# A change to a kernel

A Trainium2 kernel in raw Bass. Each change is traced through the code before it is run; then its result is given, and at the end why.

## The inputs

From the reference program:

~~~python
D_MODEL = 1024
BATCH = 1
SEQ = 512
DEPTH = 2
N_MIXERS = 2
EPS = 1e-6
LRU_WIDTH = 1280
LRU_BLOCKS = 10
LRU_BLOCK_W = LRU_WIDTH // LRU_BLOCKS
LRU_CONV = 4
LRU_C = 8.0
N_HEADS = 16
HEAD_DIM = 64
N_KV = 4
GROUP = N_HEADS // N_KV
N_BRANCH = 3
CMP_BLOCK = 32
CMP_STRIDE = 16
CMP_HIDDEN = 256
SEL_BLOCK = 64
N_SELECT = 8
WINDOW = 512
Q_BLOCK = 64
FORCED_BONUS = 1e4
NEG = -1e30
Q_COLS = N_HEADS * HEAD_DIM
KV_COLS = 2 * N_KV * HEAD_DIM
NSA_IN = Q_COLS + N_BRANCH * KV_COLS + N_BRANCH * N_HEADS
D_FF = 3072
FFN_CONV = 3
GRID_W = 64
Q_BLOCK_2 = 128
N_BRANCHES = 4
BRANCH_WIDTH = 256
A_Q_HEADS = 4
A_KV_HEADS = 2
A_HEAD_DIM = 64
ROPE_THETA = 10000.0
SSM_HEADS = 4
SSM_HEAD_DIM = 64
SSM_GROUPS = 2
SSM_STATE = 128
SSM_CONV = 5
SSM_CHUNK = 128
DIFF_HEADS = 4
DIFF_QK_DIM = 32
DIFF_V_DIM = 64
REL_BUCKETS = 32
REL_MAX_DIST = 128
SGU_GROUPS = 4
SGU_GROUP_DIM = 64
SGU_CHUNK = 128
N_EXPERTS = 16
EC_CAPACITY = 2
D_FF_EXPERT = 1024
PLE_DIM = 256
IN_WIDTH = sum(IN_SIZES)
def setup_inputs(seed=0):
    out = dict(first_inputs(seed))
    for name, value in second_inputs(seed + 1).items():
        if name != "x":
            out[name + "_2"] = value
    return out
def setup_inputs(seed=0):
    import zlib
    import numpy as np
    out = dict(_drawn_inputs(seed))
    spreads = {}
    factors = {'nsa_cmp_b1': 4.101,
     'g_qnorm_2': 8.0,
     'g_knorm_2': 8.0,
     'conv_b_2': 2.722,
     'd_skip_2': 4.017,
     'lambda_q2_2': 3.868,
     'lambda_k2_2': 5.006,
     'g_sgu_2': 2.762,
     'b_spatial_2': 2.82,
     'g_ple_2': 4.461}
    for name, (base, spread) in spreads.items():
        noise = np.random.default_rng([zlib.crc32(name.encode()), seed]).standard_normal(out[name].shape)
        drawn = base * np.exp(spread * noise) if base else spread * noise
        out[name] = __import__('jax').numpy.asarray(drawn.astype(out[name].dtype))
    for name, factor in factors.items():
        out[name] = (out[name] * factor).astype(out[name].dtype)
    return out
~~~

## The kernel

This version passes the check below. Parts that the changes do not touch are left out, as marked.

~~~python
from contextlib import ExitStack, contextmanager
import numpy as np
import concourse.bass as bass
from concourse import mybir
F32 = mybir.dt.float32
U32 = mybir.dt.uint32
F32R = mybir.dt.float32r
ALU = mybir.AluOpType
ACT = mybir.ActivationFunctionType
X = mybir.AxisListType.X
P = 128
TOK = 512
# ... lines 13 to 24 left out
HEADS, KV, GROUP, HD = 16, 4, 4, 64
CMP, STRIDE, CMP_HID = 32, 16, 256
# ... lines 27 to 33 left out
BUCKETS = 32
EXPERTS = 16
# ... lines 36 to 51 left out
    at, out = 0, {}
# ... lines 53 to 56 left out
def const_tables():
    p = np.arange(P)[:, None]
    eye = np.eye(P)
    tables = {
# ... lines 61 to 64 left out
        "half": (p // 64 == np.arange(2)[None, :]) / 64.0,
# ... lines 66 to 69 left out
        "tok": np.tile(np.arange(TOK, dtype=float), (P, 1)),
# ... lines 71 to 83 left out
    tok = np.arange(TOK)
    d = np.arange(P) % 64
    freq = np.float32(10000.0) ** (-np.arange(0, 32, 2, dtype=np.float32) / np.float32(32))
    pos = np.where((d < 32)[:, None], (tok // 64)[None, :], (tok % 64)[None, :]).astype(np.float32)
# ... lines 88 to 93 left out
    at, cols, parts = 0, {}, []
# ... lines 95 to 100 left out
def bucket_table():
    rel = np.arange(-(TOK - 1), TOK)
    half, exact = BUCKETS // 2, BUCKETS // 4
    r = np.abs(rel)
    large = exact + (np.log(np.maximum(r, 1).astype(np.float32) / exact) / np.float32(np.log(128 / exact))
                     * (half - exact)).astype(np.int32)
    b = np.where(rel > 0, half, 0) + np.where(r < exact, r, np.minimum(large, half - 1))
# ... lines 108 to 110 left out
class Weights:
    def __init__(self, source, first, slots, width, ring=None):
        self.ring = ring or list(range(first, first + slots))
        self.source, self.slots, self.width = source, len(self.ring), width
        self.units = source.shape[0]
        self.before = []
# ... lines 117 to 136 left out
def build(nc, io):
# ... lines 138 to 142 left out
    def sbuf(name, shape, dt=F32, parts=False):
# ... lines 144 to 146 left out
        return whole.enter_context(nc.sbuf_tensor(name, shape, dt))
    XT = sbuf("XT", [P, KD, TOK])
    HT = sbuf("HT", [P, KD, TOK], parts=True)
# ... lines 150 to 155 left out
    PS = whole.enter_context(nc.psum_tensor("PS", [P, 8, TOK], F32))
    def par(name, i=0, n=1):
        at, _ = pcol[name]
        return PAR[:, bass.ds(at + i, n)]
    def cst(name, a=0, n=None):
        at, w = ccol[name]
        n = w - a if n is None else n
        return CST[:, at + a:at + a + n]
# ... lines 164 to 169 left out
    def bank(b, a=0, n=TOK):
        return PS[:, b, a:a + n]
# ... lines 172 to 176 left out
    def stage(names):
        names = names.split()
        stack = ExitStack()
        last["n"] += 1
        sems = [stack.enter_context(nc.semaphore(f"st{last['n']}_{n}")) for n in names]
        s = dict(zip(names, sems))
        with nc.Block() as block:
            old = last["sems"]
            if old:
                @block.gpsimd
                def _(pool):
                    for x in old:
                        pool.sem_clear(x)
            yield block, s
        if last["stack"]:
            last["stack"].close()
        last["sems"], last["stack"] = sems, stack
# ... lines 194 to 201 left out
    def stream(sp, w, used):
        with sp.Fori(1, w.units // w.slots) as i:
            for j in range(w.slots):
                sp.wait_ge(used, (i - 1) * w.slots + j + 1)
# ... lines 206 to 211 left out
    def split_act(act, s, highs):
        for k in range(KD):
            act.wait_ge(s["normed"], k + 1)
            high_part(highs[k], HT[:, k]).then_inc(s["x_high"], 1)
# ... lines 216 to 227 left out
    def norm_dve(dve, s, gain, at=0, out=HT, highs=None, lows=None, while_root=None):
# ... lines 229 to 235 left out
        for k in range(KD):
            nc.vector.scalar_tensor_tensor(out=out[:, k], in0=XT[:, k], scalar=par(gain, at + k), in1=wk(9),
                                           op0=ALU.mult, op1=ALU.mult).then_inc(s["normed"], 1)
            if highs and k:
                dve.wait_ge(s["x_high"], k)
                low_part(lows[k - 1], HT[:, k - 1], highs[k - 1]).then_inc(s["x_low"], 1)
        if highs:
            dve.wait_ge(s["x_high"], KD)
            low_part(lows[KD - 1], HT[:, KD - 1], highs[KD - 1]).then_inc(s["x_low"], 1)
    DEFER = " squared paired summed mean deviation inverse x_high x_high_act x_low w_high w_split"
    BY_DVE = 6
    def defer_act(act, s, gain, at, highs, first, second):
        first()
        for k in range(BY_DVE, KD):
            nc.scalar.activation(r(highs[k]), XT[:, k], ACT.Copy, scale=par(gain, at + k)).then_inc(s["x_high_act"], 1)
# ... lines 251 to 262 left out
    def defer_dve(dve, s, gain, at, highs, lows, first, second):
        for k in range(BY_DVE):
            nc.vector.tensor_scalar(r(highs[k]), XT[:, k], par(gain, at + k), None, ALU.mult).then_inc(s["x_high"], 1)
        first()
        for k in range(KD):
# ... lines 268 to 270 left out
            nc.vector.scalar_tensor_tensor(out=r(lows[k]), in0=XT[:, k], scalar=par(gain, at + k),
                                           in1=r(highs[k]).bitcast(F32), op0=ALU.mult, op1=ALU.subtract).then_inc(s["x_low"], 1)
# ... lines 273 to 292 left out
    def r(ap):
        return bass.AP(tensor=rounded[ap.tensor.name], offset=ap.offset, ap=ap.ap)
    def high_part(out, x):
        return nc.scalar.activation(r(out), x, ACT.Copy)
    def low_part(out, x, high):
        return nc.vector.tensor_tensor(r(out), x, r(high).bitcast(F32), ALU.subtract)
# ... lines 299 to 302 left out
    def split_weights(pool, s, w, high, used, width=None):
        width = w.width if width is None else width
        def trip(i):
            for j in range(w.slots):
                arrived(pool, w, j, i)
                u = i * w.slots + j
                if not isinstance(i, int) or u >= 2:
                    pool.wait_ge(used, u - 1)
# ... lines 311 to 315 left out
                nc.gpsimd.tensor_tensor(r(x), x, r(h).bitcast(F32), ALU.subtract).then_inc(s["w_split"], 1)
# ... lines 317 to 319 left out
    def weight_high(act, s, w, u, j, trip, high, used, width=None):
        width = w.width if width is None else width
        arrived(act, w, j, trip)
        if not isinstance(u, int) or u >= 2:
            act.wait_ge(used, u - 1)
# ... lines 325 to 330 left out
    def in_unit(w, j, b, high, xs, k0=0, ready=None):
        for k, (x_high, x_low) in enumerate(xs):
            if ready:
                ready(k)
            at = slice((k0 + k) * P, (k0 + k + 1) * P)
            mm = three(bank(b), high[j % 2][:, at], slot(w, j)[:, at], x_high, x_low, k == 0, k == len(xs) - 1)
        return mm
    def first_units(pe, s, high, low, banks, highs, lows):
        tile = lambda k: slice(k * P, (k + 1) * P)
# ... lines 340 to 361 left out
    def out_stage(w, src, following):
# ... lines 363 to 365 left out
        with stage("used x_first highs lows banked added") as (block, s):
# ... lines 367 to 379 left out
            def _(sp):
# ... lines 381 to 383 left out
                if trips < 4:
                    for u in range(w.slots, w.units):
                        sp.wait_ge(s["used"], u - w.slots + 1)
                        sp.dma_start(slot(w, u % w.slots), w.source[u]).then_inc(filled[w.ring[u % w.slots]], 16)
                else:
                    stream(sp, w, s["used"])
            @block.tensor
            def _(pe):
                tile = lambda m: slice(m * P, (m + 1) * P)
                def unit(i, j, u):
                    final = isinstance(u, int) and u == w.units - 1
                    if isinstance(u, int) and u == 0:
# ... lines 396 to 405 left out
                        mm.then_inc(s["used"], 1)
# ... lines 407 to 412 left out
                    if not final:
                        mm.then_inc(s["used"], 1)
                every_unit(pe, unit)
            @block.scalar
            def _(act):
                def unit(i, j, u):
                    arrived(act, w, j, i)
                    if not isinstance(u, int) or u >= 2:
                        act.wait_ge(s["used"], u - 1)
# ... lines 422 to 426 left out
            def _(dve):
# ... lines 428 to 437 left out
                for m in range(KD):
                    dve.wait_ge(s["banked"], m + 1)
                    nc.vector.tensor_tensor(XT[:, m], XT[:, m], bank(m), ALU.add).then_inc(s["added"], 1)
# ... lines 441 to 460 left out
    XH, XL = [wk(k) for k in range(KD)], [HT[:, k] for k in range(KD)]
# ... lines 462 to 465 left out
    with stage("x0 x1 x2 x3 par1 par2 const1 const2 multiplied gates x_copied conv root2 gated dve_step" + NORM
# ... lines 467 to 504 left out
        def _(pe):
            pe.wait_ge(s["const1"], 16)
            norm_pe(pe, s)
            def heads(b, q, k):
                at = slice(k * P, (k + 1) * P)
# ... lines 510 to 512 left out
            def tails(b, q, k):
                at = slice(k * P, (k + 1) * P)
# ... lines 515 to 556 left out
        def _(act):
# ... lines 558 to 577 left out
            def copy(n):
# ... lines 579 to 581 left out
                nc.scalar.activation(XB[n % 2][:, LRU_K - 1:], bank(n % 2), ACT.Copy).then_inc(s["x_copied"], 1)
# ... lines 583 to 589 left out
            def tanh(n):
                j = n % 2
                act.wait_ge(s["r_i"], 2 * n + 2)
                nc.scalar.activation(SS[j], RG[j], ACT.Tanh, scale=SM[:, n:n + 1]).then_inc(s["s_a"], 1)
            def decays(n):
                j = n % 2
                nc.scalar.activation(AA[j], RG[j], ACT.Exp, scale=SM[:, n + 16:n + 17]).then_inc(s["s_a"], 1)
# ... lines 597 to 636 left out
        def _(dve):
# ... lines 638 to 660 left out
            for k in range(KD):
                v.scalar_tensor_tensor(out=HT[:, k], in0=XT[:, k], scalar=par("lru_g", k), in1=wk(9),
                                       op0=ALU.mult, op1=ALU.mult).then_inc(s["normed"], 1)
            w_low(1)
            for k in range(KD):
                dve.wait_ge(s["x_high"], k + 1)
                low_part(XL[k], HT[:, k], XH[k]).then_inc(s["x_low"], 1)
# ... lines 668 to 726 left out
    def ffn(l, following):
# ... lines 728 to 730 left out
        XH, XL = [wk(k) for k in range(KD)], [HT[:, k] for k in range(KD)]
        SQ, R = [ar(16 + k) for k in range(KD)], wk(9)
        w = ff_in[l]
        with stage("used a_scaled conv gelu gated dve_step padded" + DEFER) as (block, s):
            @block.sync
            def _(sp):
                prefetch(sp, ff_out[l])
                stream(sp, w, s["used"])
            @block.tensor
            def _(pe):
                def pair(i, j, peeled=False):
# ... lines 742 to 745 left out
                    in_unit(w, 2 * j, j, WH, list(zip(XH, XL))).then_inc(s["used"], 1)
# ... lines 747 to 749 left out
                    in_unit(w, 2 * j + 1, 2 + j, WH, list(zip(XH, XL))).then_inc(s["used"], 1)
                for mm in first_units(pe, s, WH, [slot(w, u) for u in range(2)], (0, 2), XH, XL):
                    mm.then_inc(s["used"], 1)
# ... lines 753 to 758 left out
            def _(act):
                high = lambda u, j, i: weight_high(act, s, w, u, j, i, WH, s["used"])
# ... lines 761 to 782 left out
            def _(dve):
# ... lines 784 to 792 left out
                def unit(i, j, ahead=True):
                    n = i * 2 + j
                    cw = lambda k: par("ffn_cw", (l * FF_N + n) * FF_K + k)
                    dve.wait_ge(s["used"], 2 * n + 1)
# ... lines 797 to 807 left out
                    dve.wait_ge(s["used"], 2 * n + 2)
# ... lines 809 to 819 left out
    ATT = " scored maxed exped weighed turned copied summed_v dve_step"
    SB = [wk(2 * b, 2).rearrange("p (m n) -> p m n", m=2) for b in range(3)]
    PT = [wk(6 + 2 * b, 2).rearrange("p (m n) -> p m n", m=2) for b in range(2)]
    NM, RS, RC, CO = ([SM[:, at + 2 * b:at + 2 * b + 2] for b in range(3)]
                      for at in (480, 488, 496, 504))
    class Item:
        def __init__(self, scores, bias, weigh, values, outs, scale=None):
            self.scores, self.bias, self.weigh, self.values, self.outs = scores, bias, weigh, values, outs
            self.scale = scale
    def att_pe(pe, s, items):
# ... lines 830 to 839 left out
        def turn(n):
# ... lines 841 to 846 left out
            mm.then_inc(s["turned"], 1)
# ... lines 848 to 864 left out
    def att_act(act, s, items):
        maps = len(items[0].values)
        def exps(n):
            if items[n].bias is None:
                act.wait_ge(s["maxed"], n + 1)
                if n >= 3:
                    act.wait_ge(s["turned"], n - 2)
            else:
                act.wait_ge(s["maxed"], 2 * (n + 1))
            for m in range(2):
                buf = SB[n % 3][:, m]
                if items[n].bias is None:
                    ins = nc.scalar.activation(buf, bank(2 * (n % 2) + m), ACT.Exp, bias=NM[n % 3][:, m:m + 1],
                                               scale=items[n].scale[:, m:m + 1], accum_out=RS[n % 3][:, m:m + 1])
                else:
                    ins = nc.scalar.activation(buf, buf, ACT.Exp, bias=NM[n % 3][:, m:m + 1], scale=-1.0,
                                               accum_out=RS[n % 3][:, m:m + 1])
                ins.then_inc(s["exped"], 1)
        def copy(n):
            act.wait_ge(s["turned"], n + 1)
            if n >= 2:
                act.wait_ge(s["summed_v"], n - 1)
            nc.scalar.activation(PT[n % 2][:, 0:maps], PS[:, 6:6 + maps], ACT.Copy).then_inc(s["copied"], 1)
# ... lines 888 to 892 left out
    def att_dve(dve, s, step, items):
        def shift(n):
            dve.wait_ge(s["scored"], n + 1)
            if items[n].bias is None:
                step(nc.vector.tensor_reduce(NM[n % 3], PS[:, 2 * (n % 2):2 * (n % 2) + 2], X, ALU.max, negate=True))
                nc.vector.tensor_tensor(NM[n % 3], NM[n % 3], items[n].scale, ALU.mult).then_inc(s["maxed"], 1)
                return
            if n >= 3:
                dve.wait_ge(s["turned"], n - 2)
# ... lines 902 to 920 left out
    XH, XL = [wk(k) for k in range(KD)], [HT[:, k] for k in range(KD)]
# ... lines 922 to 925 left out
    with stage("in_proj free v_feat v_turned g_w g_high g_low g_in g_feat g_turned w2 v_out gates gates_seen" + DEFER) as (block, s):
# ... lines 927 to 936 left out
        def _(pe):
# ... lines 938 to 956 left out
            for k in range(KD):
                cols = slice(k * 48, (k + 1) * 48)
# ... lines 959 to 967 left out
        def _(act):
# ... lines 969 to 982 left out
            for u in range(4):
                act.wait_ge(s["v_turned"], u + 1)
                nc.scalar.activation(VT[:, :, u * P:(u + 1) * P], bank(4 + u % 2).rearrange("p (t c) -> p t c", t=TT),
                                     ACT.Copy).then_inc(s["v_out"], 1)
# ... lines 987 to 1020 left out
    HID = wk(8, 1).rearrange("p (v h q g c) -> p v h q g c", v=2, h=2, q=2, g=2)
    KC = SM[:, 192:192 + 2 * SC_W].rearrange("p (h c) -> p h c", h=2)
    VC = wk(17, 2).rearrange("p (t c) -> p t c", t=TT)
    with stage("used blocks hidden turned act_in padded k_in v_in k_out v_out") as (block, s):
        @block.sync
        def _(sp):
            prefetch(sp, nsa_w1)
            prefetch(sp, nsa_out)
            stream(sp, nsa_w1, s["used"])
        @block.vector
        def _(dve):
            for v in range(2):
                for h in range(2):
                    for q in range(2):
                        rows = slice(64 * q, 64 * q + 64)
                        for a in range(2):
                            for odd in range(2):
                                src = ar(8 + 2 * v + h)[rows].rearrange("p (c l o) -> p o l c", l=STRIDE // 2, o=2)
                                at, _ = pcol["cmp_pos"]
                                first = at + v * CMP + a * STRIDE
                                pos = PAR[rows, first + odd:first + STRIDE:2].unsqueeze(2).to_broadcast([64, STRIDE // 2, N_CMP])
                                nc.vector.tensor_tensor(BLK[64 * odd:64 * odd + 64, v, a * 8:a * 8 + 8, q, h, :],
                                                        src[:, odd, :, a:a + N_CMP], pos, ALU.add).then_inc(s["blocks"], 1)
            nc.vector.memset(HID, 0.0).then_inc(s["padded"], 1)
# ... lines 1045 to 1052 left out
            for t in range(TT):
                rows = slice(SC_W * t, SC_W * (t + 1))
                nc.vector.tensor_copy(VC[rows, t], bank(2, 0, KV * HD)[rows]).then_inc(s["v_out"], 1)
        @block.tensor
        def _(pe):
            for v in range(2):
                pe.wait_ge(s["blocks"], 16 * v + 16)
                for u in range(4):
# ... lines 1061 to 1066 left out
                    mm.then_inc(s["used"], 1)
            for v in range(2):
                pe.wait_ge(s["hidden"], v + 1)
# ... lines 1070 to 1072 left out
                mm.then_inc(s["turned"], 1)
            pe.wait_ge(s["act_in"], 4)
            for q in range(2):
                for h in range(2):
                    mm = nc.tensor.matmul(bank(q, 0, 2 * SC_W), W2[:, h * P:(h + 1) * P],
                                          HID[:, 0, h, q].rearrange("p g c -> p (g c)"), start=(h == 0), stop=(h == 1))
            mm.then_inc(s["k_in"], 1)
            for g in range(KV):
                for t in range(TT):
                    for h in range(2):
                        mm = nc.tensor.matmul(bank(2, g * HD, HD)[SC_W * t:SC_W * (t + 1)], HID[:, 1, h, g % 2, g // 2],
# ... lines 1084 to 1086 left out
        def _(act):
            act.wait_ge(s["padded"], 1)
            for v in range(2):
                act.wait_ge(s["used"], 4 * (v + 1))
                nc.scalar.activation(HBLK[v], bank(v, 0, CMP_HID)[0:ROWS], ACT.Copy).then_inc(s["hidden"], 1)
            for v in range(2):
                act.wait_ge(s["turned"], v + 1)
                for h in range(2):
                    nc.scalar.activation(HID[:, v, h].rearrange("p q g c -> p (q g) c")[:, :, 0:N_CMP],
# ... lines 1096 to 1102 left out
    with stage("scored maxed exped weighed turned copied summed_v biased o_copied dve_step") as (block, s):
        halves = [slice(0, 64), slice(64, 128)]
# ... lines 1105 to 1119 left out
        def _(pe):
# ... lines 1121 to 1136 left out
            def turn(n):
# ... lines 1138 to 1147 left out
                mm.then_inc(s["turned"], 1)
# ... lines 1149 to 1180 left out
        def _(act):
            def exps(n):
                c, compressed, t, br = place(n)
                act.wait_ge(s["maxed"], counted(n))
                if compressed:
                    buf = SB[n % 3][:, :, 0:P]
                    nc.scalar.activation(buf, buf, ACT.Exp, scale=-1.0).then_inc(s["exped"], 1)
                    return
                for m in range(2):
                    buf = SB[n % 3][:, m, 0:P * (t + 1)]
                    nc.scalar.activation(buf, buf, ACT.Exp, bias=NM[n % 3][:, m:m + 1], scale=-1.0,
                                         accum_out=RS[n % 3][:, m:m + 1]).then_inc(s["exped"], 1)
            def copy(n):
                c, compressed, t, br = place(n)
                act.wait_ge(s["turned"], n + 1)
                if n >= 2:
                    act.wait_ge(s["summed_v"], n - 1)
                if compressed:
                    nc.scalar.activation(PT[n % 2][:, 0, 0:2 * P], bank(6, 0, 2 * P), ACT.Copy).then_inc(s["copied"], 1)
                else:
                    w = P * (t + 1)
                    nc.scalar.activation(PT[n % 2][:, :, 0:w], PS[:, 6:8, 0:w], ACT.Copy).then_inc(s["copied"], 1)
            def output(c):
                act.wait_ge(s["summed_v"], STEP * (c + 1))
                nc.scalar.activation(HT[:, c], bank(4 + c % 2), ACT.Copy).then_inc(s["o_copied"], 1)
# ... lines 1206 to 1214 left out
        def _(dve):
            v = nc.vector
            step = Steps(dve, s["dve_step"])
            def shift(n):
                c, compressed, t, br = place(n)
                dve.wait_ge(s["scored"], n + 1)
                if n >= 3:
                    dve.wait_ge(s["turned"], n - 2)
                if compressed:
# ... lines 1224 to 1230 left out
                    v.tensor_tensor(x, x, NMC.unsqueeze(3).to_broadcast([P, 2, TT, SC_W]), ALU.subtract).then_inc(s["maxed"], 1)
# ... lines 1232 to 1239 left out
            def weigh(n):
                c, compressed, t, br = place(n)
                dve.wait_ge(s["exped"], counted(n))
                if compressed:
                    first = 2 * GROUP * (c // GROUP) + c % GROUP
                    gates = GT.rearrange("p t c -> p c t")[:, first:first + GROUP + 1:GROUP, :]
# ... lines 1246 to 1262 left out
    out_stage(nsa_out, lambda k: HT[:, bass.ds(k, 1)].rearrange("p a t -> p (a t)") if not isinstance(k, int) else HT[:, k],
# ... lines 1264 to 1296 left out
    def mix_project(l):
# ... lines 1298 to 1301 left out
        XH, XL = [wk(k) for k in range(KD)], [HT[:, k] for k in range(KD)]
# ... lines 1303 to 1315 left out
        sems = ("in_proj free kq_free dt_w dt_high dt_low dt_in dt_rows dt_turned da_ready da_turned e_ready a_ready e_out sums steps_t "
                "steps_out conv silu x_t x_scaled kq_squared k_summed k_mean k_root kq_turned sin k_ready q_summed q_mean q_root rq "
                "v_turned v_out ws bs u_gelu g_squares g_mean g_root g_inverse g_normed mixed done gate_z lam_in lam_sum lam_exp "
                "lam_ready dve_step")
        with stage(sems + DEFER) as (block, s):
# ... lines 1321 to 1329 left out
            def _(pe):
                xs = list(zip(XH, XL))
                def project(n):
# ... lines 1333 to 1338 left out
                    for k in range(KD):
                        at = slice(k * P, (k + 1) * P)
# ... lines 1341 to 1350 left out
                def turn_x(c):
                    pe.wait_ge(s["silu"], c + 1)
# ... lines 1353 to 1360 left out
                for k, (high, low) in enumerate(xs):
                    cols = slice(k * 8, (k + 1) * 8)
# ... lines 1363 to 1400 left out
                for t in range(TT):
                    at = slice(t * P, (t + 1) * P)
                    nc.tensor.matmul(bank(6, t * 4, 4), VAR[:, at], cst("eps"), start=(t == 0), stop=False, skip_group_check=True)
                    for c in range(2):
                        mm = nc.tensor.matmul(bank(6, t * 4 + 2 * c, 2), SQ_KQ[1 + c][:, at], cst("half"), start=False, stop=True,
# ... lines 1406 to 1441 left out
            def _(act):
# ... lines 1443 to 1447 left out
                def silu(i):
                    act.wait_ge(s["conv"], i + 1)
                    nc.scalar.activation(ar(SX + i), ar(SX + i), ACT.Silu, bias=par("ssm_cb", l * 6 + i)).then_inc(s["silu"], 1)
                def evict_kq(i):
# ... lines 1452 to 1454 left out
                    nc.scalar.activation(ar(KQ[i]), bank(n % 4), ACT.Copy, scale=par("q_g" if i else "k_g", l)).then_inc(s["kq_free"], 1)
# ... lines 1456 to 1462 left out
                def copy_v(v, at, col):
                    act.wait_ge(s["v_turned"], v + 1)
                    nc.scalar.activation(VM[:, :, col:col + P], by_tile(bank(at)), ACT.Copy).then_inc(s["v_out"], 1)
# ... lines 1466 to 1476 left out
                silu(0)
                high(6)
                silu(1)
                silu(2)
# ... lines 1481 to 1487 left out
                silu(3)
                evict_kq(0)
                high(9)
                silu(4)
                evict_kq(1)
                high(10)
                silu(5)
# ... lines 1495 to 1528 left out
            def _(dve):
# ... lines 1530 to 1534 left out
                def evict(name, out, scale=None):
                    n = unit[name]
                    dve.wait_ge(s["in_proj"], n + 1)
                    if scale is None:
                        v.tensor_tensor(out, bank(n % 4), R, ALU.mult).then_inc(s["free"], 1)
                    else:
                        v.scalar_tensor_tensor(out=out, in0=bank(n % 4), scalar=scale, in1=R, op0=ALU.mult,
                                               op1=ALU.mult).then_inc(s["free"], 1)
                def conv(i):
# ... lines 1544 to 1547 left out
                    for k in (0, 1, 3, 4):
                        by = k - mid
                        to, of = (slice(-by, TOK), slice(0, TOK + by)) if by < 0 else (slice(0, TOK - by), slice(by, TOK))
# ... lines 1551 to 1600 left out
                step(v.tensor_tensor(LAM[:, 2:3], LAM[:, 0:1], LAM[:, 1:2], ALU.subtract))
# ... lines 1602 to 1679 left out
    def grouped(l):
        with stage("bias o_out" + ATT) as (block, s):
            items = []
            for c in range(2):
                for t in range(TT):
# ... lines 1685 to 1687 left out
                    halves = [slice(0, 64), slice(64, 128)]
# ... lines 1689 to 1699 left out
            def _(act):
                att_act(act, s, items)
                act.wait_ge(s["summed_v"], len(items))
                for c in range(2):
                    nc.scalar.activation(wk(BR + c), bank(4 + c), ACT.Copy).then_inc(s["o_out"], 1)
# ... lines 1705 to 1708 left out
    def ssm_scan(l):
# ... lines 1710 to 1714 left out
        with stage("rows_in masked g_in exped weighted y_in dve_step gated squared summed mean root inverse normed x_normed") as (block, s):
# ... lines 1716 to 1774 left out
            def _(dve):
# ... lines 1776 to 1788 left out
                def x_normed(k):
                    v.scalar_tensor_tensor(out=HT[:, k], in0=XT[:, k], scalar=par("mix_g", l * KD + k), in1=wk(9),
# ... lines 1791 to 1817 left out
    def differential(l):
        lam_init = 0.8 - 0.6 * float(np.exp(-0.3 * l))
        with stage("o_done" + ATT + HEAD_NORM) as (block, s):
            items = []
            for c in range(2):
                for hh in range(2):
                    h = 2 * c + hh
                    for t in range(TT):
                        bias = BIAS[:, h, 3 * P - P * t:3 * P - P * t + TOK]
                        def weigh(step, p, rc, co):
                            step(nc.vector.tensor_tensor(co[:, 1:2], rc[:, 1:2], LAM[:, 3:4], ALU.mult))
                            step(nc.vector.tensor_scalar(p[:, 1], p[:, 1], co[:, 1:2], None, ALU.mult))
                            return [nc.vector.scalar_tensor_tensor(out=p[:, 0], in0=p[:, 0], scalar=rc[:, 0:1], in1=p[:, 1],
                                                                   op0=ALU.mult, op1=ALU.subtract)]
                        at = lambda m: slice(64 * hh + 32 * m, 64 * hh + 32 * m + 32)
# ... lines 1833 to 1857 left out
    def merge(l):
        w = branch[l]
        SG, PR = [wk(j) for j in range(4)], [wk(4 + j) for j in range(4)]
        WH = [RING[:, 6], RING[:, 7]]
        X = [HT[:, k] for k in range(KD)] + [wk(BR + k) for k in range(2 * NB)]
        XH = [ar(8 + k) for k in range(KD + 2 * NB)]
        with stage("gates_in gates free dve_step" + SPLIT) as (block, s):
# ... lines 1865 to 1880 left out
            def _(act):
# ... lines 1882 to 1886 left out
                def unit(i, j, ahead=True):
# ... lines 1888 to 1892 left out
                    nc.scalar.activation(SG[j], bank(j), ACT.Sigmoid).then_inc(s["gates"], 1)
# ... lines 1894 to 1899 left out
            def _(dve):
# ... lines 1901 to 1909 left out
                def unit(i, j, ahead=True):
# ... lines 1911 to 1914 left out
                    v.tensor_tensor(PR[j], SG[j], bank(4 + j), ALU.mult).then_inc(s["free"], 1)
# ... lines 1916 to 1936 left out
    def hot_places(i, parity):
        out = HOTS[parity].rearrange("p t (e c) -> p t e c", e=2)
        places = PLACES[:, :, bass.ds(i * 2, 2)].unsqueeze(3).to_broadcast([P, TT, 2, CAP])
        return nc.vector.tensor_tensor(out, cst("place").unsqueeze(1).unsqueeze(1).to_broadcast([P, TT, 2, CAP]), places,
                                       ALU.is_equal)
    def route(l, pw):
# ... lines 1943 to 1949 left out
        with stage("w_in scaled squared paired logits_in logits_out logits_t summed mean root act_exp aff_ready aff_t tok_t tok_out "
                   "picked places_t hots dve_step") as (block, s):
# ... lines 1952 to 1960 left out
            def _(pe):
                pe.wait_ge(s["w_in"], 16)
                for k in range(KD):
                    pe.wait_ge(s["scaled"], k + 1)
                    mm = nc.tensor.matmul(bank(0)[0:EXPERTS], WR[:, k * EXPERTS:(k + 1) * EXPERTS], HT[:, k],
                                          start=(k == 0), stop=(k == KD - 1))
                mm.then_inc(s["logits_in"], 1)
                pe.wait_ge(s["paired"], 6)
                for t in range(TT):
                    for k in (0, 4):
                        mm = nc.tensor.matmul(bank(7, t, 1), SQ[k][:, t * P:(t + 1) * P], cst("ones", 0, 1),
                                              start=(k == 0), stop=(k == 4))
                mm.then_inc(s["summed"], 1)
                pe.wait_ge(s["logits_out"], 1)
                for t in range(TT):
                    mm = nc.tensor.transpose(bank(1, t * EXPERTS, EXPERTS), LT[:, t * P:(t + 1) * P],
                                             cst("ident")[0:EXPERTS, 0:EXPERTS])
                mm.then_inc(s["logits_t"], 1)
                pe.wait_ge(s["aff_ready"], 1)
                for t in range(TT):
                    mm = nc.tensor.transpose(bank(0, t * P, P)[0:EXPERTS], AF[:, t], cst("ident"))
                mm.then_inc(s["aff_t"], 1)
                for t in range(TT):
                    for half in range(2):
                        n = 2 * t + half
                        if n >= 4:
                            pe.wait_ge(s["tok_out"], n - 3)
                        for k in range(4):
                            mm = nc.tensor.transpose(bank(2 + n % 4, k * P, P), HT[:, 4 * half + k, t * P:(t + 1) * P], cst("ident"))
                        mm.then_inc(s["tok_t"], 1)
                pe.wait_ge(s["picked"], 1)
                for t in range(TT):
                    mm = nc.tensor.transpose(bank(6, t * EXPERTS, EXPERTS), PL[:, t * P:(t + 1) * P],
                                             cst("ident")[0:EXPERTS, 0:EXPERTS])
                mm.then_inc(s["places_t"], 1)
            @block.scalar
            def _(act):
                for k in range(KD):
                    nc.scalar.activation(SQ[k], XT[:, k], ACT.Square).then_inc(s["squared"], 1)
                act.wait_ge(s["logits_in"], 1)
                nc.scalar.activation(LT, bank(0)[0:EXPERTS], ACT.Copy).then_inc(s["logits_out"], 1)
                act.wait_ge(s["mean"], 1)
                nc.scalar.activation(R4, R4, ACT.Sqrt).then_inc(s["root"], 1)
                nc.scalar.preload_act_table(ACT.Exp)
                act.wait_ge(s["dve_step"], 3)
                for t in range(TT):
                    nc.scalar.activation(AF[:, t], bank(1, t * EXPERTS, EXPERTS), ACT.Exp, bias=MXR[:, t:t + 1],
                                         scale=R4[:, t:t + 1], accum_out=SU[:, t:t + 1]).then_inc(s["act_exp"], 1)
                for n in range(8):
                    act.wait_ge(s["tok_t"], n + 1)
                    nc.scalar.activation(HN[:, n // 2, (n % 2) * TOK:(n % 2 + 1) * TOK], bank(2 + n % 4), ACT.Copy,
                                         scale=R4[:, n // 2:n // 2 + 1]).then_inc(s["tok_out"], 1)
            @block.vector
            def _(dve):
                v = nc.vector
                step = Steps(dve, s["dve_step"])
                for k in range(KD):
                    v.tensor_scalar(HT[:, k], XT[:, k], par("moe_g", l * KD + k), None, ALU.mult).then_inc(s["scaled"], 1)
                defer_sums(dve, s, SQ)
                dve.wait_ge(s["summed"], 1)
                v.tensor_scalar(R4, bank(7, 0, TT), 1.0 / D, EPS, ALU.mult, ALU.add).then_inc(s["mean"], 1)
                dve.wait_ge(s["logits_t"], 1)
                step(v.tensor_reduce(MX, logits(), X, ALU.max, negate=True))
                dve.wait_ge(s["root"], 1)
                step(v.reciprocal(R4, R4))
                step(v.tensor_tensor(MXR, MX, R4, ALU.mult))
                dve.wait_ge(s["act_exp"], TT)
                step(v.reciprocal(SU, SU))
                v.tensor_tensor(AF, AF, SU.unsqueeze(2).to_broadcast([P, TT, EXPERTS]), ALU.mult).then_inc(s["aff_ready"], 1)
                step(v.tensor_copy(AFID[:, :, 0:1], cst("tok_p").unsqueeze(2)))
                dve.wait_ge(s["aff_t"], 1)
                step(v.tensor_copy(AT, bank(0)[0:EXPERTS]))
                for r in range(CAP // 8):
                    best = VALS[:, r * 8:(r + 1) * 8]
                    step(v.max(best, AT))
                    step(v.match_replace(AT, best, AT, -1.0))
                step(v.tensor_scalar(AT, AT, 0.0, None, ALU.is_lt))
                step(v.tensor_tensor_scan(PL, cst("ones")[0:EXPERTS, 0:1].to_broadcast([EXPERTS, TOK]), AT, 0.0, ALU.mult, ALU.add))
                v.tensor_tensor(PL, PL, AT, ALU.mult).then_inc(s["picked"], 1)
                dve.wait_ge(s["places_t"], 1)
                step(v.tensor_copy(PLACES, bank(6, 0, TT * EXPERTS).rearrange("p (t e) -> p t e", t=TT)))
                hot_places(0, 0).then_inc(s["hots"], 1)
    def experts(l):
        PAIRS = EXPERTS // 2
        UN = 3 * KD
# ... lines 2046 to 2058 stand in the diff
                    sp.wait_ge(s["used"], n - MOE_R + 1)
                    sp.dma_start(moe_slot(q), io["moe"][l, bass.ds(n, 1)].rearrange("a p n -> p (a n)")
                                 ).then_inc(moe_filled[q % MOE_R], 16)
                with sp.Fori(0, PAIRS - 1) as i:
                    for q in range(UN):
                        load(i * UN + (q + MOE_R), q)
                for q in range(UN - MOE_R):
                    load((PAIRS - 1) * UN + q + MOE_R, q)
                sp.wait_ge(s["used"], PAIRS * UN - MOE_R + 5)
                prefetch(sp, ple_w[l])
            @block.tensor
            def _(pe):
                def token_step(i, parity, k):
                    if k == 0:
                        pe.wait_ge(s["hots"], i)
                    for t in range(TT):
                        mm = nc.tensor.matmul(bank(k // 4, (k % 4) * P, P), HN[:, t, k * P:(k + 1) * P],
                                              HOTS[parity][:, t], start=(t == 0), stop=(t == TT - 1))
                    if k == KD - 1:
                        mm.then_inc(s["x_in"], 1)
                def first_tokens(n):
                    for k in (2 * n, 2 * n + 1):
                        for t in range(TT):
                            mm = nc.tensor.matmul(bank(4 + n, (k % 2) * P, P), HN[:, t, k * P:(k + 1) * P],
                                                  HOTS[0][:, t], start=(t == 0), stop=(t == TT - 1))
                    mm.then_inc(s["first_in"], 1)
                def matrix_step(i, first, b, rows, k):
                    q = first + k
                    pe.wait_ge(moe_filled[q % MOE_R], before + i * (16 * UN // MOE_R) + 16 * (q // MOE_R + 1))
                    w = moe_slot(q)
                    for half in range(2):
                        for e in range(2):
                            mm = nc.tensor.matmul(bank(b + half)[e * CAP:(e + 1) * CAP], rows[:, k, e * CAP:(e + 1) * CAP],
                                                  w[:, e * D + half * TOK:e * D + (half + 1) * TOK],
                                                  start=(k == 0), stop=(k == KD - 1))
# ... lines 2094 to 2105 stand in the diff
                                              start=(t == 0), stop=(t == TT - 1))
                    mm.then_inc(s["sel_in"], 1)
                def pair(i, parity, first=False, final=False):
                    if first:
                        for n in range(2):
                            first_tokens(n)
                    else:
                        pe.wait_ge(s["x_out"], i)
                    for k in range(KD):
                        if first and k % 2 == 0:
                            pe.wait_ge(s["first_out"], k // 2 + 1)
                        matrix_step(i, 0, 0, XE[parity], k)
                        if first and k in (1, 3):
                            first_tokens(2 + k // 2)
                        if not first and k >= 2:
                            back_step(i - 1, k - 2)
                    for k in range(KD):
                        matrix_step(i, KD, 2, XE[parity], k)
                        if not first and k < 2:
                            back_step(i - 1, KD - 2 + k)
                        if not final and k >= 2 and k < 7:
                            if k == 2:
                                pe.wait_ge(s["silu"], i + 1)
                            token_step(i + 1, 1 - parity, k - 2)
                    if not final:
                        token_step(i + 1, 1 - parity, 5)
                        token_step(i + 1, 1 - parity, 6)
                    if not first:
                        pe.wait_ge(s["added"], i * KD)
                    for k in range(KD):
                        pe.wait_ge(s["hidden"], i * 2 + k // 4 + 1)
                        mm = nc.tensor.transpose(bank(6 + k // 4, (k % 4) * P, P), HID[:, k // 4, (k % 4) * P:(k % 4 + 1) * P],
                                                 cst("ident"))
                    mm.then_inc(s["turned"], 1)
                    if not final:
                        token_step(i + 1, 1 - parity, 7)
                    pe.wait_ge(s["h_out"], i + 1)
                    for k in range(KD):
                        matrix_step(i, 2 * KD, 4, HI, k)
                        if k == 1:
                            select(parity)
                pair(0, 0, first=True)
                with pe.Fori(0, PAIRS // 2 - 1) as i2:
                    pair(i2 * 2 + 1, 1)
                    pair(i2 * 2 + 2, 0)
                pair(PAIRS - 1, 1, final=True)
                for k in range(KD):
                    back_step(PAIRS - 1, k)
            @block.scalar
            def _(act):
                def taken(i, parity):
                    act.wait_ge(s["x_in"], i)
                    nc.scalar.activation(XE_FLAT[parity], PS[:, 0:2].rearrange("p b n -> p (b n)"),
                                         ACT.Copy).then_inc(s["x_out"], 1)
                def pair(i, parity, final=False):
                    act.wait_ge(s["used"], i * UN + KD)
                    nc.scalar.activation(SG, PS[:, 0:2], ACT.Silu).then_inc(s["silu"], 1)
                    act.wait_ge(s["turned"], i + 1)
                    nc.scalar.activation(wk(16, 2), PS[:, 6:8].rearrange("p b n -> p (b n)"), ACT.Copy).then_inc(s["h_out"], 1)
# ... lines 2165 to 2171 stand in the diff
                                         ACT.Copy).then_inc(s["first_out"], 1)
                pair(0, 0)
                with act.Fori(0, PAIRS // 2 - 1) as i2:
                    pair(i2 * 2 + 1, 1)
                    pair(i2 * 2 + 2, 0)
                pair(PAIRS - 1, 1, final=True)
# ... lines 2178 to 2188 stand in the diff
                        hot_places(i + 1, 1 - parity).then_inc(s["hots"], 1)
                    if not first:
                        add_back(i - 1)
                    dve.wait_ge(s["silu"], i + 1)
                    dve.wait_ge(s["used"], i * UN + 2 * KD)
                    for half in range(2):
                        v.tensor_tensor(HID[:, half], SG[:, half], bank(2 + half), ALU.mult).then_inc(s["hidden"], 1)
                    dve.wait_ge(s["sel_in"], i + 1)
                    chosen = bank(7, 0, EXPERTS + 1)
                    v.tensor_copy(ID, chosen[:, 0:1]).then_inc(s["sel_out"], 1)
                    for e in range(2):
# ... lines 2200 to 2211 stand in the diff
        SG, PR, PE_ = [wk(10 + j) for j in range(4)], [wk(14 + j) for j in range(4)], wk(18, 2)
        WH = [AR[:, b * SLOT_W:(b + 1) * SLOT_W] for b in range(2)]
        XH, XL = [wk(k) for k in range(KD)], [HT[:, k] for k in range(KD)]
        PH, PL = [ar(8 + k) for k in range(2)], [PE_[:, k * TOK:(k + 1) * TOK] for k in range(2)]
        SQ, R = [ar(10 + k) for k in range(KD)], wk(9)
        with stage("p_in p_high p_low gates_in scaled_in gates free products added" + DEFER) as (block, s):
            @block.sync
            def _(sp):
                sp.dma_start(PE_, io["pT"][l]).then_inc(s["p_in"], 16)
                if following:
                    following(sp)
                stream(sp, w, s["gates_in"])
            @block.tensor
            def _(pe):
                first_units(pe, s, WH, [slot(w, u) for u in range(2)], (0, 1), XH, XL)
                pe.wait_ge(s["p_low"], 2)
                for n in range(KD):
                    j = n % 4
                    if n >= 2:
                        pe.wait_ge(s["w_split"], n + 1)
                        if n >= 4:
                            pe.wait_ge(s["free"], n - 3)
                        in_unit(w, j, j, WH, list(zip(XH, XL)))
                    if n == 3:
                        pe.wait_ge(s["inverse"], 1)
                    in_unit(w, j, 4 + j, WH, list(zip(PH, PL)), KD).then_inc(s["gates_in"], 1)
                    if n == 1:
                        defer_pe(pe, s, SQ)
            @block.scalar
            def _(act):
                high = lambda u: weight_high(act, s, w, u, u % 4, u // 4, WH, s["gates_in"])
                defer_act(act, s, "ple_g", l * KD, XH, lambda: high(0), lambda: high(1))
                act.wait_ge(s["p_in"], 16)
                for k in range(2):
                    high_part(PH[k], PL[k]).then_inc(s["p_high"], 1)
                for ins in squares_act(SQ):
                    ins.then_inc(s["squared"], 1)
                high(2)
                high(3)
                defer_root(act, s)
                for n in range(KD):
                    if n + 4 < KD:
                        high(n + 4)
                    act.wait_ge(s["scaled_in"], n + 1)
                    nc.scalar.activation(SG[n % 4], SG[n % 4], ACT.Sigmoid).then_inc(s["gates"], 1)
            @block.vector
            def _(dve):
                v = nc.vector
                low = lambda u: weight_low(dve, s, w, u, u % 4, WH)
                defer_dve(dve, s, "ple_g", l * KD, XH, XL, lambda: low(0), lambda: low(1))
                for k in range(2):
                    dve.wait_ge(s["p_high"], k + 1)
                    low_part(PL[k], PL[k], PH[k]).then_inc(s["p_low"], 1)
                defer_sums(dve, s, SQ)
                defer_inverse(dve, s, lambda: low(2), lambda: low(3))
                for n in range(KD):
                    dve.wait_ge(s["gates_in"], n + 1)
                    v.tensor_tensor(SG[n % 4], bank(n % 4), R, ALU.mult).then_inc(s["scaled_in"], 1)
                    if n + 4 < KD:
                        low(n + 4)
                    dve.wait_ge(s["gates"], n + 1)
                    v.tensor_tensor(PR[n % 4], SG[n % 4], bank(4 + n % 4), ALU.mult).then_inc(s["free"], 1)
                    dve.wait_ge(s["free"], n + 1)
                    v.tensor_tensor(XT[:, n], XT[:, n], PR[n % 4], ALU.add).then_inc(s["added"], 1)
    windows = bass.AP(tensor=rows_dram.tensor, offset=0, ap=[[1, P], [2 * TOK, 4], [1, SPAN]])
    HALF = SPAN // 2
    HOT, ROWS2 = HT[0:BUCKETS, 0:2], HT[0:4, 2:4]
    with stage("hot rows copied rows_stored shifted flipped out_copied stored" + NORM) as (block, s):
        @block.sync
        def _(sp):
            sp.dma_start(HOT, io["hot"].rearrange("p (b n) -> p b n", b=2)).then_inc(s["hot"], 16)
            sp.wait_ge(s["copied"], 1)
            sp.dma_start(rows_dram.rearrange("p (b n) -> p b n", b=2), ROWS2).then_inc(s["rows_stored"], 16)
            sp.wait_ge(s["rows_stored"], 16)
            sp.dma_start(BIAS, windows).then_inc(s["shifted"], 16)
            sp.wait_ge(s["out_copied"], 8)
            sp.dma_start(bias_dram, wk(10, 7)).then_inc(s["stored"], 16)
            sp.wait_ge(s["stored"], 16)
        @block.tensor
        def _(pe):
# ... lines 2292 to 2307 left out
        def _(dve):
            dve.wait_ge(s["rows"], 1)
            nc.vector.tensor_copy(ROWS2, PS[0:4, 0:2]).then_inc(s["copied"], 1)
# ... lines 2311 to 2325 left out
    with stage("stored" + NORM) as (block, s):
# ... lines 2327 to 2336 left out
        def _(sp):
            sp.wait_ge(s["normed"], KD)
            sp.dma_start(io["out"].rearrange("p (k t) -> p k t", k=KD), HT[:, :, :]).then_inc(s["stored"], 16)
# ... lines 2340 to 2365 left out
        at, w = cols[name]
# ... lines 2367 to 2423 left out
    for at, name in enumerate(("w_exp_gate_2", "w_exp_up_2", "w_exp_down_2")):
# ... lines 2425 to 2465 left out
~~~

## The check

Each version is built for the chip and then run in the instruction-level simulator with its race detector on. The run must end, and the outputs must be finite and agree with the reference within bounds. A version can fail by a data race, a semaphore race, a deadlock, NaN or inf, wrong values, a read of memory that it has not written, or a refusal by the build. The simulator fills memory that was never written with NaN and refuses most reads of bytes that still belong to an earlier tile.

## Change 1, to the kernel above

~~~diff
--- before.py
+++ after.py
@@ -2046,13 +2046,12 @@
         before = 16 * UN // MOE_R * PAIRS * l
         XE_FLAT = [HT[:, 0:2].rearrange("p a t -> p (a t)"), wk(2, 2)]
         XE = [x.rearrange("p (k c) -> p k c", k=KD) for x in XE_FLAT]
-        HID = HT[:, 2:4]
-        SG = HT[:, 4:6]
-        YS = HT[:, 6:8]
+        HID = SG = HT[:, 4:6]
+        YH, YL = HT[:, 6:8], HT[:, 2:4]
         HI = wk(16, 2).rearrange("p (k c) -> p k c", k=KD)
         CM = wk(18)
         ID, VALUE = SM[:, 0:1], SM[:, 1:2]
-        with stage("used first_in first_out x_in x_out silu hidden turned h_out y_out combs back added hots sel_in sel_out") as (block, s):
+        with stage("used first_in first_out x_in x_out silu hidden turned h_out y_high y_low combs back added hots sel_in sel_out") as (block, s):
             @block.sync
             def _(sp):
                 def load(n, q):
@@ -2094,12 +2093,14 @@
                     mm.then_inc(s["used"], 1)
                 def back_step(i, k):
                     if k == 0:
-                        pe.wait_ge(s["y_out"], i + 1)
                         pe.wait_ge(s["combs"], i + 1)
+                    if k % 4 == 0:
+                        pe.wait_ge(s["y_low"], i * 2 + (k // 4 + 1))
                     if k >= 2:
                         pe.wait_ge(s["added"], i * KD + (k - 1))
-                    nc.tensor.matmul(bank(6 + k % 2), YS[:, k // 4, (k % 4) * P:(k % 4 + 1) * P], CM,
-                                     start=True, stop=True).then_inc(s["back"], 1)
+                    at = slice((k % 4) * P, (k % 4 + 1) * P)
+                    nc.tensor.matmul(bank(6 + k % 2), r(YH[:, k // 4, at]), r(CM), start=True, stop=False)
+                    nc.tensor.matmul(bank(6 + k % 2), r(YL[:, k // 4, at]), r(CM), start=False, stop=True).then_inc(s["back"], 1)
                 def select(parity):
                     for t in range(TT):
                         mm = nc.tensor.matmul(bank(7, 0, EXPERTS + 1), HOTS[parity][:, t], AFID[:, t],
@@ -2165,7 +2166,8 @@
                     if not final:
                         taken(i + 1, 1 - parity)
                     act.wait_ge(s["used"], i * UN + UN)
-                    nc.scalar.activation(YS, PS[:, 4:6], ACT.Copy).then_inc(s["y_out"], 1)
+                    act.wait_ge(s["sel_out"], i * 3 + 3)
+                    nc.scalar.activation(r(YH), PS[:, 4:6], ACT.Copy, scale=VALUE).then_inc(s["y_high"], 1)
                 for n in range(4):
                     act.wait_ge(s["first_in"], n + 1)
                     nc.scalar.activation(XE_FLAT[0][:, n * 2 * P:(n + 1) * 2 * P], bank(4 + n, 0, 2 * P),
@@ -2178,11 +2180,18 @@
             @block.vector
             def _(dve):
                 v = nc.vector
+                def y_low(i):
+                    dve.wait_ge(s["y_high"], i + 1)
+                    for half in range(2):
+                        v.scalar_tensor_tensor(r(YL[:, half]), bank(4 + half), VALUE, YH[:, half], ALU.mult,
+                                               ALU.subtract).then_inc(s["y_low"], 1)
                 def add_back(i):
                     for k in range(KD):
                         dve.wait_ge(s["back"], i * KD + (k + 1))
                         v.tensor_tensor(XT[:, k], XT[:, k], bank(6 + k % 2), ALU.add).then_inc(s["added"], 1)
                 def pair(i, parity, first=False, final=False):
+                    if not first:
+                        y_low(i - 1)
                     if not final:
                         if not first:
                             dve.wait_ge(s["sel_in"], i)
@@ -2200,12 +2209,13 @@
                         rows = slice(e * CAP, (e + 1) * CAP)
                         v.tensor_copy(VALUE[rows], chosen[rows, bass.ds(i * 2 + (1 + e), 1)]).then_inc(s["sel_out"], 1)
                     dve.wait_ge(s["sel_out"], i * 3 + 3)
-                    v.tensor_scalar(CM, cst("tok"), ID, VALUE, ALU.is_equal, ALU.mult).then_inc(s["combs"], 1)
+                    v.tensor_scalar(r(CM), cst("tok"), ID, None, ALU.is_equal).then_inc(s["combs"], 1)
                 pair(0, 0, first=True)
                 with dve.Fori(0, PAIRS // 2 - 1) as i2:
                     pair(i2 * 2 + 1, 1)
                     pair(i2 * 2 + 2, 0)
                 pair(PAIRS - 1, 1, final=True)
+                y_low(PAIRS - 1)
                 add_back(PAIRS - 1)
     def embed(l, following):
         w = ple_w[l]
~~~

### Trace

1. The diff, hunk by hunk.
 - Buffers: `HID` moves from HT[:, 2:4] onto `SG` at HT[:, 4:6]; `YS` becomes `YH` = HT[:, 6:8], and `YL` = HT[:, 2:4] is new. Semaphore `y_out` becomes `y_high` and `y_low`.
 - PE `back_step`: the wait on `y_out` goes, `y_low` is waited at k = 0 and 4, and one fp32 matmul becomes two float32r matmuls into bank 6 + k%2.
 - ACT: waits `sel_out`, then writes `r(YH)` from banks 4 and 5 scaled by `VALUE`.
 - DVE `y_low(i)`: reads banks 4 and 5, VALUE and YH, writes `r(YL)`. It is called at the head of each later pair.
 - `CM` is written as a 0/1 map without VALUE, through `r`.
 - A tail `y_low(PAIRS - 1)` precedes the last `add_back`.

2. Does sharing HID and SG lose data? In pair i, ACT writes SG and raises `silu`. DVE waits `silu` >= i+1, then `tensor_tensor(HID[:, half], SG[:, half], bank(2 + half), ALU.mult)` runs in place, element on the same element. PE transposes wait `hidden` i*2+1 and i*2+2. The next Silu write comes in ACT's pair i+1, after ACT has waited `turned` >= i+1 in pair i, an increment on the last transpose. The Trainium skill's TensorE page states that MATMULs complete in program order, so that increment covers all eight transposes. The alias holds for pair 0, the middle pairs and pair 7.

3. Do YH, YL and XE overlap? XE_FLAT[0] is HT 0:2, YL is 2:4, SG/HID is 4:6 and YH is 6:8. CM is wk(18), HI is wk(16, 2) and XE_FLAT[1] is wk(2, 2). These are disjoint. HT data from `route` was used in an earlier Block.

4. VALUE for ACT. DVE raises `sel_out` once for ID and twice for VALUE, so 3 per pair. ACT waits i*3+3: 3 in pair 0, 12 in pair 3, 24 in pair 7. All increments come from DVE in order, so the value names the second VALUE copy. When is VALUE overwritten? In DVE pair i+1, after `y_low(i)` has waited `y_high` >= i+1, which closes the ACT read. DVE's own read in `y_low(i)` is also done: `back_step(i, 4)` waits `y_low` 2i+2, and `add_back(i)` waits the resulting `back` before the new copies.

5. Is YH overwritten while in use? ACT writes it in pair i after `used` >= i*UN + UN. With UN = 24 that is 24 for pair 0 and 48 for pair 1. PE reaches its down matmuls of pair 1 only after `added` >= 8, which follows `back` 8, which follows both matmuls of k = 7 and `y_low` 2. So PE's and DVE's reads of YH for pair 0 are over. The same chain holds at pair 7 with `added` 56.

6. Is YL overwritten early? DVE `y_low(i)` comes after `add_back(i-1)`, which waited `back` up to 8i. `back` is now raised only by the second matmul of each k, so its count stays 8 per pair, and in-order completion covers the first matmul.

7. Banks 4 and 5. PE finishes them at `used` 24(i+1). ACT reads both, then raises `y_high`; DVE waits that before it reads. The two readers therefore do not collide. PE next writes them in pair i+1's down matmuls, after `added` >= 8(i+1), which implies `y_low` 2(i+1). Meanwhile PE works on banks 0 to 3 and 6, 7. For pair 0 the `first_tokens` use of banks 4 to 7 precedes all of this through `first_out`.

8. Could the new head wait deadlock? DVE pair 1 begins with `y_low(0)`, needing `y_high` 1. ACT needs `x_in` 1, then `used` 24 and `sel_out` 3. `x_in` 1 comes from `token_step(1, ...)`, which waits `hots` >= 1, issued by DVE in pair 0. `sel_out` 3 is also in DVE pair 0, after PE's `select` at k = 1. PE reaches `used` 24 without anything from DVE pair 1. In pair 1, PE's `back_step(0, 0)` waits `y_low` 1, which DVE gives before its other work. `hots` 2, now behind `y_low(0)`, is needed only in PE's second loop at k = 2. At the end DVE runs `y_low(7)` raising 15 and 16; PE waits 7*2+1 = 15 and 16, then `add_back(7)`. No cycle appears.

9. CM. The write in pair i follows `add_back(i-1)`, so PE's reads are over. PE still waits `combs` >= i+1 before k = 0, which also protects bank 7, read by the VALUE copies. CM is read as float32r and is written through `r(CM)`; its 0 and 1 lose nothing to rounding.

10. Float32r operands. `r` looks up `rounded[ap.tensor.name]`. HT is already written through it by `low_part(XL[k], ...)` with XL = HT[:, k], and wk by `high_part` on XH. All three operands YH, YL and CM have float32r writers. YH is read by DVE as plain `YH[:, half]`, whereas other code writes `r(high).bitcast(F32)`. Does the plain name miss the write? `r` carries the same offset and pattern, and `defer_dve` likewise writes `r(lows[k])` onto HT's plain bytes. The lines that build `rounded` are left out; the use shown treats it as the same memory, and `y_high` orders the access.

11. Accumulation in bank 6 + k%2: `start=True, stop=False`, then `start=False, stop=True`, adjacent on PE. The PSUM page says the first clears the bits of the bank and the second adds. At k >= 2 the wait `added` >= 8i + k - 1 closes the earlier read of that bank.

12. Arithmetic. Before: Y^T times (match * VALUE). Now (Y * VALUE)^T times match, with VALUE per partition e*64 + c, the contraction row in both. YL is Y*VALUE minus the rounded part, itself rounded; the pair keeps close to fp32 precision. Widths are [128, 128] against [128, 512], one bank.

13. Operand legality. `y_low` has one PSUM tensor, one SBUF tensor and a [P, 1] scalar, all starting at partition 0, output 4 bytes wide in SBUF. ACT takes `scale=VALUE` as elsewhere with `par(...)`. The positional order of `scalar_tensor_tensor` matches the keyword order used elsewhere. The dropped second scalar uses `None` as in `defer_dve`.

14. Weighing: no race, cycle or value fault follows from the printed lines. The riskiest new access is DVE's read of banks 4/5 and YH, closed by `dve.wait_ge(s["y_high"], i + 1)` and, against PE, by `pe.wait_ge(s["added"], i * KD)`. What remains is a builder or simulator objection to the plain view of YH. The forecast is that the version passes.

Verdict before the run: it passes the check (chance of passing: 86 in 100).

### Result

The version read memory that it had not written, or went out of bounds.

~~~text
RuntimeError: Attempt to read data for sbuf tensor HT (id: 8) accessed memory that's potentially conflicting with
  - HT_r (line 145, 
~~~

## Trying a fix

The message names a read of SBUF tensor HT (id: 8) in memory potentially conflicting with HT_r (line 145); it is cut there, so byte range and instruction are missing. In pair i, ACT writes `r(YH)`, thus HT[:, 6:8] through its rounded name, and raises `y_high`. DVE's `y_low(i)` waits for it, then reads `YH[:, half]` as plain HT, the line change 1 added. The wait orders the read, but the plain name does not own the written bytes; step 10 raised this and wrongly dismissed it. `defer_dve` only writes through `r`; its `in1` is `r(highs[k]).bitcast(F32)`. A repair can read by the written name as F32. Mending the read keeps the float32r writer the matmul needs. The printed reads of YL and CM already use `r`.

~~~diff
--- before.py
+++ after.py
@@ -2184,5 +2184,5 @@
                     dve.wait_ge(s["y_high"], i + 1)
                     for half in range(2):
-                        v.scalar_tensor_tensor(r(YL[:, half]), bank(4 + half), VALUE, YH[:, half], ALU.mult,
+                        v.scalar_tensor_tensor(r(YL[:, half]), bank(4 + half), VALUE, r(YH[:, half]).bitcast(F32), ALU.mult,
                                                ALU.subtract).then_inc(s["y_low"], 1)
                 def add_back(i):
~~~

With the patch, the write of YH, the DVE read and the PE reads all go through HT_r, and the bitcast keeps the subtraction in F32 as in `low_part` and `defer_dve`. No semaphore count, buffer or engine order changes. The risk left is a second fault hidden behind the first, in the shared HID and SG, in the ACT read of VALUE or in the accuracy bounds; the printed waits cover the orders, so a pass is likely. Chance of passing: 90 in 100.

The patched version passed the check.

The pass confirms that the operand `YH[:, half]` was the refused read and that no second fault stood behind it under this check; the patched version was not run on a chip. Address, values and order stay as they were, since `y_high` already ordered the read, so the patch quiets the check while the program does the same. It gives up no overlap and no part of change 1.

## Why change 1 failed

`r` returns `bass.AP(tensor=rounded[ap.tensor.name], ...)` with the same offset and pattern, a second name over the same bytes. The lines that build `rounded` are left out; that the two names share the bytes rests on its use in the printed code and on the message, which names `HT_r`. The message is cut short, so the rule is inferred from it, from the printed code that passes and from the patch that passed: most reads under one name, this one among them, are refused where the other name made the last write, even after a wait. Before change 1, `YS` was written and read as plain `HT`, so its lines were never exposed.

By the code only the checker objects: a chip would read the same bytes in the same order. Not run.

The trace in hindsight. Step 10 went wrong. It asked "Does the plain name miss the write?" and closed with "the use shown treats it as the same memory, and `y_high` orders the access". It assumed that equal bytes and an ordered wait satisfy the check, which also goes by the name that wrote the bytes.

Its supporting example is true but does not bear on the question: `defer_dve` does write `r(lows[k])` onto HT's bytes, but that line shows a write, not a plain read of rounded bytes. The same instruction reads its rounded operand as `r(highs[k]).bitcast(F32)`, and `low_part` and `split_weights` read `r(high).bitcast(F32)` and `r(h).bitcast(F32)`. These three printed reads showed the pattern to follow before the run.

Step 14 named "a builder or simulator objection to the plain view of YH" as what remained, then forecast a pass. Step 9 is sound for `CM`, since both its writer and its matmul readers use `r(CM)`.

To carry over. When a change makes a buffer's writer go through an alias such as `r(...)`, check that every reader of those bytes, until they are written again under the plain name, uses the same alias, with a bitcast if plain float32 is wanted; a semaphore between them does not satisfy the simulator's ownership check.
